# A change to a kernel

A Trainium2 kernel in Tile for eight cores. Each change is traced through the code before it is run; then its result is given, and at the end why.

## The inputs

From the reference program:

~~~python
D_MODEL = 1024
BATCH = 1
SEQ = 1024
DEPTH = 2
N_A_LAYERS = DEPTH // 2
N_B_LAYERS = DEPTH - N_A_LAYERS
A_KEY_DIM = 128
A_HEADS = D_MODEL // A_KEY_DIM
A_VAL_DIM = D_MODEL // A_HEADS
A_DK = A_HEADS * A_KEY_DIM
A_DV = A_HEADS * A_VAL_DIM
A_CHUNK = 64
B_HEAD_DIM = 128
B_HEADS = D_MODEL // B_HEAD_DIM
B_WIDTH = B_HEADS * B_HEAD_DIM
B_Q_BLOCK = 128
D_FF = ((8 * D_MODEL // 3 + 127) // 128) * 128
CONV_W = 3
EPS = 1e-6
NEG_INF = -1e30
kernel_name = "yoco_hgrn2_fox_adaln_convffn"
_drawn_inputs = setup_float32
def setup_float32(seed: int = 0) -> dict:
    key = jax.random.key(0)
    ks = jax.random.split(key, 20)
    f32 = jnp.float32
    D = D_MODEL
    def nrm(k, shape, scale):
        return jax.random.normal(k, shape, f32) * scale
    return {
        "x": nrm(ks[0], (BATCH, SEQ, D), 1.0),
        "c": nrm(ks[1], (BATCH, D), 1.0),
        "ada_w": nrm(ks[2], (DEPTH, D, 6 * D), 0.5 * D ** -0.5),
        "ada_b": nrm(ks[3], (DEPTH, 6 * D), 0.02),
        "a_w_in": nrm(ks[4], (N_A_LAYERS, D, 2 * A_DK + 2 * A_DV), D ** -0.5),
        "a_lb_logits": nrm(ks[5], (N_A_LAYERS + 1, A_DK), 0.1),
        "a_norm_g": 1.0 + nrm(ks[6], (N_A_LAYERS, A_VAL_DIM), 0.02),
        "a_w_out": nrm(ks[7], (N_A_LAYERS, A_DV, D), A_DV ** -0.5),
        "kv_ada_w": nrm(ks[8], (D, 2 * D), 0.5 * D ** -0.5),
        "kv_ada_b": nrm(ks[9], (2 * D,), 0.02),
        "kv_w": nrm(ks[10], (D, 2 * B_WIDTH + B_HEADS), D ** -0.5),
        "kv_b_f": 3.0 + nrm(ks[11], (B_HEADS,), 0.5),
        "k_norm_g": 1.0 + nrm(ks[12], (B_HEAD_DIM,), 0.02),
        "b_w_q": nrm(ks[13], (N_B_LAYERS, D, 2 * B_WIDTH), D ** -0.5),
        "q_norm_g": 1.0 + nrm(ks[14], (N_B_LAYERS, B_HEAD_DIM), 0.02),
        "b_w_out": nrm(ks[15], (N_B_LAYERS, B_WIDTH, D), B_WIDTH ** -0.5),
        "ffn_w_up": nrm(ks[16], (DEPTH, D, 2 * D_FF), D ** -0.5),
        "ffn_conv_w": nrm(ks[17], (DEPTH, CONV_W, 2 * D_FF), CONV_W ** -0.5),
        "ffn_conv_b": nrm(ks[18], (DEPTH, 2 * D_FF), 0.02),
        "ffn_w_down": nrm(ks[19], (DEPTH, D_FF, D), D_FF ** -0.5),
    }
def setup_float32(seed=0):
    import zlib
    import numpy as np
    out = dict(_drawn_inputs(seed))
    spreads = {}
    factors = {'a_lb_logits': 8.0,
     'a_norm_g': 8.0,
     'kv_ada_b': 8.0,
     'kv_b_f': 32.088,
     'k_norm_g': 40.232,
     'q_norm_g': 37.704,
     'ffn_conv_b': 7.241}
    for name, (base, spread) in spreads.items():
        noise = np.random.default_rng([zlib.crc32(name.encode()), seed]).standard_normal(out[name].shape)
        drawn = base * np.exp(spread * noise) if base else spread * noise
        out[name] = __import__('jax').numpy.asarray(drawn.astype(out[name].dtype))
    for name, factor in factors.items():
        out[name] = (out[name] * factor).astype(out[name].dtype)
    return out
def setup_inputs():
    return {k: jnp.asarray(v).astype(jnp.bfloat16) for k, v in setup_float32(0).items()}
~~~

## The kernel

This version passes the check below. Parts that the changes do not touch are left out, as marked.

~~~python
# ... lines 1 to 5 stand in the diff
from concourse import mybir
BF = mybir.dt.bfloat16
F32 = mybir.dt.float32
U8 = mybir.dt.uint8
A = mybir.ActivationFunctionType
O = mybir.AluOpType
AX = ("core_a", "core_b", "hbm")
GROUPS = [list(range(8))]
EPS = 1e-6
D = 1024
DFF = 2816
HS = DFF // 8
KT = [128, 128, 96]
CHUNKS = [(0, 512), (512, 512)]
C = 64
def input_shard_spec():
    return {
        "x": (None, None, AX),
        "c": (None, AX),
        "ada_w": (None, AX, None),
        "kv_ada_w": (AX, None),
        "a_lb_logits": (None, AX),
# ... lines 28 to 35 left out
class _Kernel:
    def __init__(self, tc, ins, outs, es):
        self.tc, self.nc, self.ins, self.out = tc, tc.nc, ins, outs[0]
        self.V, self.S, self.G, self.P, self.SP = (
            tc.nc.vector, tc.nc.scalar, tc.nc.gpsimd, tc.nc.tensor, tc.nc.sync)
        self.pid = tc.nc.sync.partition_id()
        self.cp = es.enter_context(tc.tile_pool(name="const", bufs=1))
        self.wp = es.enter_context(tc.tile_pool(name="work", bufs=2))
        self.pp = es.enter_context(tc.tile_pool(name="psum", bufs=1, space=bass.MemoryType.PSUM))
    def const(self, shape, dt, name):
        return self.cp.tile(shape, dt, name=name)
    def work(self, shape, dt, tag, bufs=2):
        return self.wp.tile(shape, dt, name=tag, tag=tag, bufs=bufs)
    def mm_tile(self, shape=(128, 512), dt=F32):
        return self.pp.tile(list(shape), dt, name="mm", tag="mm", bufs=6)
    def pt_tile(self, shape=(128, 512), dt=F32):
        return self.pp.tile(list(shape), dt, name="pt", tag="pt", bufs=2)
    def load(self, out, in_, after=None):
        d = self.SP.dma_start(out=out, in_=in_)
        if after is not None:
            self.tc.add_manual_dep(
                d.ins, after.ins.name,
                mybir.DependencyInfo(mybir.DependencyClass.Sync, mybir.DependencyReason.DATA),
                reason="pace the weight loads")
        return d
    def later(self, out, in_):
        self.queue.append((out, in_))
    def pump(self, after, n=1):
        for _ in range(min(n, len(self.queue))):
            self.load(*self.queue.pop(0), after)
    def exchange(self, dst, src, stream=None, **pattern):
        with self.tc.collective(replica_groups=GROUPS, shared_outs=[dst], sems=1, stream=stream) as cc:
            (sem,) = cc.sems
            inc = cc.remote_dma_broadcast_einops(dst, src, remote_sem=sem, **pattern)
            cc.wait_inc(sem, inc, acquire=[dst])
            self.in_turn(cc.last_trigger)
            return cc.last_trigger
    def behind(self, inst, earlier):
        self.tc.add_manual_dep(
            inst.ins, earlier.ins.name,
            mybir.DependencyInfo(mybir.DependencyClass.NoSync, mybir.DependencyReason.DATA),
            reason="order of issue")
    def in_turn(self, inst):
# ... lines 79 to 88 stand in the diff
        bf = ml_dtypes.bfloat16
        eye = np.eye(128)
        tabs = {}
        def table(name, arr, dt, npdt):
            t = self.const(list(arr.shape), dt, name)
            h = nc.inline_tensor(np.ascontiguousarray(arr.astype(npdt)), name="tab_" + name)
            tabs[name] = (t, h)
            return t
        self.ident = table("ident", eye, BF, bf)
        self.identf = table("identf", eye, F32, np.float32)
        q, k = np.arange(128)[:, None], np.arange(128)[None, :]
# ... lines 100 to 105 stand in the diff
        self.ones512 = self.const([128, 512], BF, "ones512")
        self.eps = self.const([128, 1], F32, "eps")
        G.memset(self.eps[:], EPS)
        self.lnhalf = self.const([128, 1], F32, "lnhalf")
        V.memset(self.lnhalf[:], math.log(0.5))
        self.nhalf = self.const([128, 8], F32, "nhalf")
        G.memset(self.nhalf[:], -0.5)
        self.rmask = self.const([128, 512], BF, "rmask")
        V.memset(self.ones[:], 1.0 / D)
        V.memset(self.onesn[:], 1.0 / 128)
        G.memset(self.onesf[:], -1.0)
        G.memset(self.ones512[:], 1.0)
# ... lines 118 to 151 stand in the diff
        for v in range(6, 12):
            self.later(self.ada(v), ins["ada_w"][1, :, (v - 6) * D:(v - 5) * D])
        for v in range(12, 14):
            self.later(self.ada(v), ins["kv_ada_w"][:, (v - 12) * D:(v - 11) * D])
# ... lines 156 to 179 stand in the diff
        V.tensor_scalar(lb[:, 0:1], lb[:, 3:4], -0.25, 0.25, op0=O.mult, op1=O.add)
        V.tensor_scalar(lb[:, 1:2], lb[:, 3:4], 0.25, 0.75, op0=O.mult, op1=O.add)
        V.tensor_scalar(lb[:, 2:3], lb[:, 3:4], 0.25, -0.25, op0=O.mult, op1=O.add)
        self.lb = lb
        self.ghalf = self.const([128, 1], F32, "ghalf")
        V.tensor_scalar(self.ghalf[:], self.vcol[:, 16:17], 0.5, None, op0=O.mult)
        self.qg = self.const([128, 1], F32, "qg")
        V.tensor_scalar(self.qg[:], self.vcol[:, 18:19], -(128.0 ** -0.5), None, op0=O.mult)
        self.state = self.const([128, 128], F32, "state")
        V.memset(self.state[:], 0.0)
        self.state0 = self.const([128, 128], BF, "state0")
        V.memset(self.state0[:], 0.0)
        self.sT = [self.const([128, 512], BF, f"sT{i}") for i in range(2)]
        for t in self.sT:
            V.memset(t[:], 0.0)
        self.kT = self.const([128, D], BF, "kT")
        self.vall = self.const([128, 8, 128], BF, "vall")
        self.cumF = self.const([128, D], F32, "cumF")
        self.halo = [[self.const([128, 2], BF, f"halo{l}_{i}") for i in range(6)] for l in range(2)]
    def modulation(self, vs):
        n = len(vs)
        ps = self.pt_tile((128, 8, n))
        for s in range(8):
            for i, v in enumerate(vs):
                self.P.matmul(ps[:, s, i:i + 1], lhsT=self.ada(v)[:, s * 128:(s + 1) * 128],
# ... lines 205 to 214 left out
    def queue_first(self):
        ins, pid = self.ins, self.pid
# ... lines 217 to 226 left out
        self.wup, self.wdn = [], []
# ... lines 228 to 231 left out
    def queue_ffn(self, l, buf):
        ins, pid = self.ins, self.pid
# ... lines 234 to 244 left out
    def queue_att(self, late):
        ins, pid = self.ins, self.pid
        self.wk = late[:, 0:1024].rearrange("p (k n) -> p k n", k=8)
# ... lines 248 to 250 left out
        self.bf = self.const([128, 1], BF, "bf")
# ... lines 252 to 256 left out
        for h in range(2):
            self.later(self.wq[:, :, h, :], r(ins["b_w_q"][0, :, bass.ds(pid * 128 + h * D, 128)]))
        self.later(self.wo[:], r(ins["b_w_out"][0, :, :]))
    def conv_cols(self):
        self.cwc = []
        for m in range(3):
            w = KT[m]
            ps = self.pt_tile((128, 16), BF)
            self.P.transpose(ps[0:w, :], self.cw[:, m * 128:m * 128 + w], self.ident[0:16, 0:16])
            t = self.const([128, 16], F32, f"cwc{m}")
            self.V.tensor_copy(t[0:w, :], ps[0:w, :])
            self.cwc.append(t)
    def x_in(self, c):
        t0, T = CHUNKS[c]
        ps = self.pt_tile((128, T), BF)
        for i in range(T // 128):
            self.P.transpose(ps[:, i * 128:(i + 1) * 128], self.xo[:, t0 // 128 + i, :], self.ident[:])
        self.V.tensor_copy(self.xr[:, t0:t0 + T], ps[:])
    def norm(self, c, mods):
        t0, T = CHUNKS[c]
        x = self.xr[:, t0:t0 + T]
        sq = self.work([128, T], BF, "sq")
        self.S.activation(sq[:], x, A.Square)
        nt = T // 128
        p1 = self.pt_tile((128, nt))
        for i in range(nt):
            self.P.matmul(p1[:, i:i + 1], lhsT=sq[:, i * 128:(i + 1) * 128], rhs=self.ones[:, 0:1], start=True, stop=True)
        ss = self.work([128, nt], F32, "ss")
# ... lines 285 to 306 stand in the diff
        for n, (sc, sh) in enumerate(mods):
            h = self.work([128, T], BF, "h")
            if n == 0:
                self.V.tensor_scalar(h[:], xn[:], self.modp[:, sc:sc + 1], self.mod[:, sh:sh + 1], op0=O.mult, op1=O.add)
            else:
                self.S.activation(h[:], xn[:], A.Identity, scale=self.modp[:, sc:sc + 1], bias=self.mod[:, sh:sh + 1])
            g = self.work([128, 8, T], BF, "gath", bufs=4)
            self.exchange(g[:], h[:], stream=f"c{c}", repeat="R p f -> S p R f")
            res.append(g)
        self.h[c] = res
    def proj(self, ps, w, h):
        last = None
# ... lines 319 to 331 stand in the diff
        V, S, G, P = self.V, self.S, self.G, self.P
# ... lines 333 to 447 stand in the diff
        return g
    def mix_out(self, c, w, gate):
        t0, T = CHUNKS[c]
        g = self.g[c]
        ps = self.mm_tile((128, T))
        self.proj(ps[:], lambda r: w[:, r, :], g)
        x = self.xr[:, t0:t0 + T]
        self.V.scalar_tensor_tensor(x, ps[:], self.mod[:, gate:gate + 1], x, op0=O.mult, op1=O.add)
    def ffn(self, c, l):
# ... lines 457 to 493 stand in the diff
            ps = [self.mm_tile((128, T)) for _ in range(4)]
            for ms in ((0, 1), (2,)):
                for s in range(4):
                    for m in ms:
                        w = KT[m]
# ... lines 499 to 510 stand in the diff
        self.exchange(rec[:], part[:], stream=f"c{c}", rearrange="R p S f -> S p R f")
        self.rec[c] = rec
    def ffn_add(self, c, gate):
        V = self.V
        t0, T = CHUNKS[c]
        rec = self.rec[c]
        a = rec[:, 0:4, :]
        V.tensor_tensor(a, rec[:, 0:4, :], rec[:, 4:8, :], op=O.add)
        b = rec[:, 0:2, :]
        V.tensor_tensor(b, rec[:, 0:2, :], rec[:, 2:4, :], op=O.add)
        d = self.work([128, T], F32, "xn")
        V.tensor_tensor(d[:], b[:, 0, :], b[:, 1, :], op=O.add)
        x = self.xr[:, t0:t0 + T]
        V.scalar_tensor_tensor(x, d[:], self.mod[:, gate:gate + 1], x, op0=O.mult, op1=O.add)
    def fox(self, c):
        V, S, G, P = self.V, self.S, self.G, self.P
# ... lines 527 to 537 stand in the diff
                vp = self.mm_tile((128, 2, 130))
            for r in range(8):
# ... lines 540 to 574 stand in the diff
        op = self.mm_tile((128, T))
        pr, dl, pts = {}, {}, {}
        def logits(i):
            gi = t0 // 128 + i
            nk = (gi + 1) * 128
            qs = qT[:, i * 128:(i + 1) * 128]
            ss = self.work([128, D], F32, "th")
            mx = self.work([128, 4], F32, "mx", bufs=3)
            low = 3.0e38
            for k0 in range(0, nk, 512):
                kw = min(512, nk - k0)
                sp_ = self.mm_tile((128, kw))
                P.matmul(sp_[:], lhsT=qs, rhs=self.kT[:, k0:k0 + kw], start=True, stop=k0 + kw < nk)
                if k0 + kw == nk:
                    P.matmul(sp_[:, kw - 128:kw], lhsT=self.ident[:], rhs=self.cpos[:], start=False, stop=True)
                col = mx[:, k0 // 512:k0 // 512 + 1]
                V.tensor_tensor_reduce(ss[:, k0:k0 + kw], sp_[:], self.cumF[:, k0:k0 + kw], 1.0, low, O.add, O.min,
                                       accum_out=col)
                low = col
            pr[i] = self.work([128, D], BF, "pr")
            S.activation(pr[i][:, 0:nk], ss[:, 0:nk], A.Exp, scale=-1.0, bias=low, accum_out=mx[:, 2:3])
            V.reciprocal(mx[:, 3:4], mx[:, 2:3])
            dl[i] = self.work([128, 128], BF, "dgl")
            V.tensor_scalar(dl[i][:], self.ident[:], mx[:, 3:4], 0.5, op0=O.mult, op1=O.mult)
        def flip(i):
            gi = t0 // 128 + i
            pts[i] = self.work([128, 8, 128], BF, "pT")
            for j in range(gi + 1):
                if j % 4 == 0:
                    pt = self.pt_tile((128, 4, 128))
                P.matmul(pt[:, j % 4, :], lhsT=pr[i][:, j * 128:(j + 1) * 128], rhs=dl[i][:], start=True, stop=True)
                if j % 4 == 3 or j == gi:
                    j0 = j // 4 * 4
                    (V.tensor_copy if j0 else S.copy)(pts[i][:, j0:j + 1, :], pt[:, 0:j + 1 - j0, :])
# ... lines 609 to 615 left out
        yield
        for i in range(nt):
            flip(i)
            if i + 2 < nt:
                logits(i + 2)
            yield
            values(i)
        og = self.work([128, T], BF, "og")
        V.scalar_tensor_tensor(og[:], tg[:], 1.0, op[:], op0=O.add, op1=O.mult)
        self.g[c] = self.gather_heads(c, og)
    def store(self, c):
        t0, T = CHUNKS[c]
        nt = T // 128
        xb = self.work([128, T], BF, "h")
        self.V.tensor_copy(xb[:], self.xr[:, t0:t0 + T])
        ps = self.pt_tile((128, T), BF)
        for i in range(nt):
            self.P.transpose(ps[:, i * 128:(i + 1) * 128], xb[:, i * 128:(i + 1) * 128], self.ident[:])
        xt = self.work([128, nt, 128], BF, "og")
        self.V.tensor_copy(xt[:].rearrange("p t d -> p (t d)"), ps[:])
        f = self.work([128, nt, 8, 128], BF, "gath", bufs=4)
        self.exchange(f[:], xt[:], stream=f"c{c}", repeat="R p t d -> S p t R d")
# ... lines 638 to 686 stand in the diff
        go(norm[1], 1)
        go(ffn[0], 1)
        go(norm[1], 1)
        go(ffn[0], 1)
        go(norm[1])
        go(ffn[0])
# ... lines 693 to 715 stand in the diff
        go(fox[1], 1)
# ... lines 717 to 727 stand in the diff
        go(norm[1], 1)
        go(ffn[0], 1)
        go(norm[1], 1)
# ... lines 731 to 737 stand in the diff
        go(ffn[1])
        self.ffn_add(1, 11)
        self.store(1)
~~~

## The check

Each version is built for the chip and then run in the instruction-level simulator with its race detector on. The run must end, and the outputs must be finite and agree with the reference within bounds. A version can fail by a data race, a semaphore race, a deadlock, NaN or inf, wrong values, a read of memory that it has not written, or a refusal by the build. The simulator fills memory that was never written with NaN and refuses most reads of bytes that still belong to an earlier tile. Tile gives a tile its slot at its first write; tiles of one tag take their slots in the order in which the code first writes them, while other ready work may be reordered; a deadlock over slots is found when the kernel is built.

## Change 1, to the kernel above

~~~diff
--- before.py
+++ after.py
@@ -1,5 +1,6 @@
 import math
 from contextlib import ExitStack
+from types import SimpleNamespace
 import ml_dtypes
 import numpy as np
 import concourse.bass as bass
@@ -79,10 +80,8 @@
         if self.pool_last is not None:
             self.behind(inst, self.pool_last)
         self.pool_last = inst
-    def table(self, name, after):
-        ld = self.S.preload_act_table_set(name)
-        self.behind(ld, after)
-        return ld
+    def logs(self):
+        self.S.preload_act_table_set("natural_log_exp_and_others")
     def setup(self):
         nc, ins, pid = self.nc, self.ins, self.pid
         V, S, G, P = self.V, self.S, self.G, self.P
@@ -100,6 +99,8 @@
         self.cpos = table("cpos", np.where(k <= q, 0.0, 1e30), BF, bf)
         s, c = np.arange(128)[:, None], np.arange(512)[None, :] % 128
         self.cmask = table("cmask", (s <= c) & (s // C == c // C), U8, np.uint8)
+        k, c = np.arange(4)[:, None], np.arange(512)[None, :]
+        self.pick = table("pick", k == c // 128, BF, bf)
         self.ones = self.const([128, 128], BF, "ones")
         self.onesn = self.const([128, 128], BF, "onesn")
         self.onesf = self.const([128, 128], F32, "onesf")
@@ -118,34 +119,34 @@
         G.memset(self.rmask[:], 1.0)
         G.memset(self.rmask[:].rearrange("p (n c) -> p n c", c=C)[:, :, 0:1], 0.0)
         self.queue, self.pool_last = [], None
-        self.load(tabs["ident"][0][:], tabs["ident"][1][:])
         xo = self.const([128, 8, 128], BF, "xo")
         xv = ins["x"][0, :, :].rearrange("(t p) d -> p t d", p=128)
-        self.load(xo[:, 0:4, :], xv[:, 0:4, :])
         ccol = self.const([128, 1], BF, "ccol")
         S.dma_start(out=ccol[:], in_=ins["c"][0:1, :].rearrange("o d -> d o"))
         adaa = self.cp.tile([128, 8704], BF, name="adaa", tag="adaa", bufs=1)
         adab = self.cp.tile([128, 6 * D], BF, name="adab", tag="adab", bufs=1)
         self.ada = lambda v: adaa[:, v * D:(v + 1) * D] if v < 8 else adab[:, (v - 8) * D:(v - 7) * D]
+        self.load(tabs["ident"][0][:], tabs["ident"][1][:])
+        self.load(xo[:, 0:4, :], xv[:, 0:4, :])
+        S.dma_start(out=adaa[:, 0:2 * D], in_=ins["ada_w"][0, :, 0:2 * D])
         vr = self.const([32, 128], BF, "vr")
         V.memset(vr[:], 0.0)
-        self.load(adaa[:, 0:2 * D], ins["ada_w"][0, :, 0:2 * D])
         self.load(vr[0:12, :], ins["ada_b"][:, :].rearrange("l (v d) -> (l v) d", d=D)[:, bass.ds(pid * 128, 128)])
+        self.load(vr[12:14, :], ins["kv_ada_b"][:].rearrange("(v d) -> v d", d=D)[:, bass.ds(pid * 128, 128)])
+        S.dma_start(out=vr[14:16, :], in_=ins["a_lb_logits"][:, :])
+        S.dma_start(out=vr[16:17, :], in_=ins["a_norm_g"][:, :])
+        S.dma_start(out=vr[17:18, :], in_=ins["k_norm_g"][:].rearrange("(o d) -> o d", o=1))
+        S.dma_start(out=vr[18:19, :], in_=ins["q_norm_g"][:, :])
+        self.load(tabs["identf"][0][:], tabs["identf"][1][:])
+        self.load(tabs["pick"][0][:], tabs["pick"][1][:])
         self.load(xo[:, 4:8, :], xv[:, 4:8, :])
-        S.dma_start(out=vr[14:16, :], in_=ins["a_lb_logits"][:, :])
         self.win = self.const([128, 8, 512], BF, "win")
         def win(j):
             return (self.win[:, :, j * 128:(j + 1) * 128],
                     ins["a_w_in"][0, :, bass.ds(pid * 128 + j * D, 128)].rearrange("(k p) n -> p k n", p=128))
-        self.load(vr[12:14, :], ins["kv_ada_b"][:].rearrange("(v d) -> v d", d=D)[:, bass.ds(pid * 128, 128)])
-        S.dma_start(out=vr[16:17, :], in_=ins["a_norm_g"][:, :])
-        S.dma_start(out=vr[17:18, :], in_=ins["k_norm_g"][:].rearrange("(o d) -> o d", o=1))
-        S.dma_start(out=vr[18:19, :], in_=ins["q_norm_g"][:, :])
-        self.later(*win(1))
-        self.later(*win(0))
-        self.later(*win(3))
-        self.later(*win(2))
-        for name in ("cmask", "identf", "cpos"):
+        for j in (1, 0, 3, 2):
+            self.later(*win(j))
+        for name in ("cmask", "cpos"):
             self.later(tabs[name][0][:], tabs[name][1][:])
         for v in range(2, 6):
             self.later(self.ada(v), ins["ada_w"][0, :, v * D:(v + 1) * D])
@@ -156,24 +157,30 @@
         self.xo = xo
         self.xr = self.const([128, D], F32, "xr")
         self.x_in(0)
-        self.norms = [self.norm(c, [(1, 0)]) for c in range(len(CHUNKS))]
-        next(self.norms[0])
+        first = self.norm(0, [(1, 0)])
+        next(first)
         self.pump(self.trigger, 3)
+        th = self.const([128, 2], F32, "cth")
         self.cact = self.const([128, 1], BF, "cact")
-        S.activation(self.cact[:], ccol[:], A.Silu)
+        S.activation(th[:, 0:1], ccol[:], A.Tanh, scale=0.5)
+        V.tensor_scalar(th[:, 1:2], ccol[:], 0.5, None, op0=O.mult)
+        V.scalar_tensor_tensor(self.cact[:], th[:, 0:1], 1.0, th[:, 1:2], op0=O.add, op1=O.mult)
+        self.mod = self.const([128, 14], F32, "mod")
+        self.modp = self.const([128, 14], F32, "modp")
         mods = self.modulation([0, 1])
         next(mods)
-        next(self.norms[0])
-        self.x_in(1)
-        next(self.norms[1])
-        self.pump(self.trigger, 1)
         vp = self.pt_tile((128, 32), BF)
         P.transpose(vp[:], vr[:], self.ident[0:32, 0:32])
         self.vcol = self.const([128, 32], F32, "vcol")
         V.tensor_copy(self.vcol[:], vp[:])
-        self.mod = self.const([128, 14], F32, "mod")
-        self.modp = self.const([128, 14], F32, "modp")
+        next(first)
         next(mods, None)
+        next(first, None)
+        self.x_in(1)
+        self.second = self.norm(1, [(1, 0)])
+        next(self.second)
+        self.pump(self.trigger, 1)
+        next(self.second)
         lb = self.const([128, 4], F32, "lb")
         V.tensor_tensor(lb[:, 3:4], self.vcol[:, 14:15], self.vcol[:, 15:16], op=O.subtract)
         S.activation(lb[:, 3:4], lb[:, 3:4], A.Tanh, scale=0.5)
@@ -285,22 +292,21 @@
         self.V.tensor_copy(ss[:], p1[:])
         s8 = self.work([128, 8, nt], F32, "s8")
         self.trigger = self.exchange(s8[:], ss[:], stream=f"c{c}", repeat="R p f -> S p R f")
+        yield
         rt = self.work([128, nt], F32, "rt")
         self.V.tensor_reduce(rt[:], s8[:].rearrange("p r f -> p f r"), axis=mybir.AxisListType.X, op=O.add)
-        self.V.tensor_scalar(rt[:], rt[:], EPS, None, op0=O.add)
+        self.in_turn(self.G.tensor_scalar(rt[:], rt[:], EPS, -0.5, op0=O.add, op1=O.pow))
         yield
-        self.in_turn(self.G.tensor_tensor(rt[:], rt[:], self.nhalf[:, 0:nt], op=O.pow))
-        yield
+        pr = self.pt_tile((nt, 128))
+        self.P.matmul(pr[:], lhsT=rt[:], rhs=self.identf[:], start=True, stop=True)
+        rh = self.work([nt, 2, 128], BF, "rh")
+        self.V.tensor_copy(rh[:, 0, :], pr[:])
+        self.V.tensor_tensor(rh[:, 1, :], pr[:], rh[:, 0, :], op=O.subtract)
         p2 = self.pt_tile((128, T))
-        rh = self.work([128, 2, nt], BF, "rh")
-        self.V.tensor_copy(rh[:, 0, :], rt[:])
-        self.V.tensor_tensor(rh[:, 1, :], rt[:], rh[:, 0, :], op=O.subtract)
-        dg = self.work([128, 2, nt, 128], BF, "dgr", bufs=1)
-        for j in range(2):
-            self.V.tensor_tensor(dg[:, j, :, :], self.ident[:].rearrange("p (o n) -> p o n", o=1).to_broadcast([128, nt, 128]),
-                                 rh[:, j, :].rearrange("p (n o) -> p n o", o=1).to_broadcast([128, nt, 128]), op=O.mult)
-        for j in range(2):
-            self.P.matmul(p2[:], lhsT=self.ones1[:], rhs=dg[:, j, :, :], start=(j == 0), stop=(j == 1))
+        for i in range(nt):
+            for j in range(2):
+                self.P.matmul(p2[:, i * 128:(i + 1) * 128], lhsT=self.pick[0:nt, i * 128:(i + 1) * 128], rhs=rh[:, j, :],
+                              start=(j == 0), stop=(j == 1))
         xn = self.work([128, T], F32, "xn")
         self.V.tensor_tensor(xn[:], x, p2[:], op=O.mult)
         res = []
@@ -319,13 +325,11 @@
         for r in range(8):
             last = self.P.matmul(ps, lhsT=w(r), rhs=h[:, r, :], start=(r == 0), stop=(r == 7))
         return last
-    def head_r(self, sq, T, table=None):
+    def head_r(self, sq, T):
         p2 = self.pt_tile((128, T))
         self.P.matmul(p2[:], lhsT=self.onesn[:], rhs=sq[:], start=True, stop=True)
-        r = self.work([128, T], F32, "r")
-        ln = self.S.activation(r[:], p2[:], A.Ln, bias=self.eps[:, 0:1])
-        if table is not None:
-            self.behind(ln, table)
+        r = self.work([128, T], F32, "r", bufs=3)
+        self.S.activation(r[:], p2[:], A.Ln, bias=self.eps[:, 0:1])
         self.S.activation(r[:], r[:], A.Exp, scale=-0.5)
         return r
     def hgrn(self, c):
@@ -333,115 +337,111 @@
         t0, T = CHUNKS[c]
         N, nt = T // C, T // 128
         (h,) = self.h[c]
-        fp = self.mm_tile((128, T))
-        self.first = self.proj(fp[:], lambda r: self.win[:, r, 128:256], h)
-        yield
+        M = SimpleNamespace()
+        fp, qp, gp, vp = (self.mm_tile((128, T)) for _ in range(4))
         t = self.work([128, D], F32, "th")[:, 0:T]
-        a0 = S.activation(t, fp[:], A.Tanh, scale=0.5)
-        lf = self.work([128, T], F32, "lf")
-        k = self.work([128, T], BF, "k")
-        b = self.work([128, T], F32, "b")
-        b3 = b[:].rearrange("p (n c) -> p n c", c=C)
-        dm, dl = t, lf[:]
-        def decay(after):
-            ld = self.table("natural_log_exp_and_others", after)
-            self.behind(S.activation(lf[:], t, A.Ln, scale=self.lb[:, 0:1], bias=self.lb[:, 1:2]), ld)
-            V.tensor_tensor_scan(b[:], self.rmask[:, 0:T], lf[:], 0.0, op0=O.mult, op1=O.add)
-            V.tensor_tensor(dl.rearrange("p (n c) -> p n c", c=C), b3[:, :, C - 1:C].to_broadcast([128, N, C]), b3,
-                            op=O.subtract)
-            V.tensor_scalar(k[:], t, self.lb[:, 2:3], self.lb[:, 0:1], op0=O.mult, op1=O.add)
-            V.tensor_tensor(dm.rearrange("p (n c) -> p n c", c=C), b3, b3[:, :, C // 2:C // 2 + 1].to_broadcast([128, N, C]),
-                            op=O.subtract)
-            return ld
-        if c == 0:
-            decay(a0)
-        yield
-        qp = self.mm_tile((128, T))
-        self.proj(qp[:], lambda r: self.win[:, r, 0:128], h)
-        yield
-        tq = self.work([128, T], F32, "r")
-        S.activation(tq[:], qp[:], A.Tanh, scale=0.5)
-        q = self.work([128, T], BF, "q")
-        V.scalar_tensor_tensor(q[:], tq[:], 1.0, qp[:], op0=O.add, op1=O.mult)
-        yield
-        gp = self.mm_tile((128, T))
-        self.proj(gp[:], lambda r: self.win[:, r, 384:512], h)
-        yield
+        lf, b = (self.work([128, T], F32, n) for n in ("lf", "b"))
+        k, q, gs = (self.work([128, T], BF, n) for n in ("k", "q", "gs"))
+        tq, tg = (self.work([128, T], F32, "r", bufs=3) for _ in range(2))
         e = [self.work([128, T], BF, f"e{i}", bufs=1) for i in range(4)]
         qi, ki, qx, ks = e
-        tg = self.work([128, T], F32, "r")
-        if c:
-            self.rms_table = decay(S.activation(tg[:], gp[:], A.Tanh, scale=0.5))
-        S.activation(e[3][:], dl, A.Exp)
-        V.tensor_tensor(ks[:], k[:], e[3][:], op=O.mult)
+        v, kst = (self.work([128, nt, 128], BF, n) for n in ("v", "kst"))
         dc = self.work([128, N], F32, "dc")
-        S.activation(dc[:], b3[:, :, C - 1], A.Exp)
-        S.activation(e[1][:], dm, A.Exp, scale=-1.0)
-        S.activation(e[0][:], dm, A.Exp, bias=self.lnhalf[:, 0:1])
-        V.tensor_tensor(ki[:], k[:], e[1][:], op=O.mult)
-        V.tensor_tensor(qi[:], q[:], e[0][:], op=O.mult)
-        S.activation(e[2][:], b[:], A.Exp, bias=self.lnhalf[:, 0:1])
-        if c == 0:
+        chunks = lambda ap: ap.rearrange("p (n c) -> p n c", c=C)
+        b3 = chunks(b[:])
+        def f_pe():
+            self.first = self.proj(fp[:], lambda r: self.win[:, r, 128:256], h)
+        def f_tanh():
+            S.activation(t, fp[:], A.Tanh, scale=0.5)
+        def f_log():
+            S.activation(lf[:], t, A.Ln, scale=self.lb[:, 0:1], bias=self.lb[:, 1:2])
+        def k_gate():
+            V.tensor_scalar(k[:], t, self.lb[:, 2:3], self.lb[:, 0:1], op0=O.mult, op1=O.add)
+        def scan():
+            V.tensor_tensor_scan(b[:], self.rmask[:, 0:T], lf[:], 0.0, op0=O.mult, op1=O.add)
+            V.tensor_tensor(chunks(lf[:]), b3[:, :, C - 1:C].to_broadcast([128, N, C]), b3, op=O.subtract)
+            V.tensor_tensor(chunks(t), b3, b3[:, :, C // 2:C // 2 + 1].to_broadcast([128, N, C]), op=O.subtract)
+        def q_pe():
+            self.proj(qp[:], lambda r: self.win[:, r, 0:128], h)
+        def q_tanh():
+            S.activation(tq[:], qp[:], A.Tanh, scale=0.5)
+        def q_gate():
+            V.scalar_tensor_tensor(q[:], tq[:], 1.0, qp[:], op0=O.add, op1=O.mult)
+        def g_pe():
+            self.proj(gp[:], lambda r: self.win[:, r, 384:512], h)
+        def g_tanh():
             S.activation(tg[:], gp[:], A.Tanh, scale=0.5)
-        yield
-        vp = self.mm_tile((128, T))
-        for i in range(nt):
-            for r in range(8):
-                P.matmul(vp[:, i * 128:(i + 1) * 128], lhsT=h[:, r, i * 128:(i + 1) * 128],
-                         rhs=self.win[:, r, 256:384], start=(r == 0), stop=(r == 7))
-        v = self.work([128, nt, 128], BF, "v")
-        S.activation(v[:].rearrange("p t d -> p (t d)"), vp[:], A.Identity)
-        yield
-        kp = self.pt_tile((128, T), BF)
-        for i in range(nt):
-            P.transpose(kp[:, i * 128:(i + 1) * 128], ks[:, i * 128:(i + 1) * 128], self.ident[:])
-        kst = self.work([128, nt, 128], BF, "kst")
-        V.tensor_copy(kst[:].rearrange("p t d -> p (t d)"), kp[:])
-        yield
-        ap = [self.mm_tile((128, nt, 128)) for _ in range(2)]
-        for n in range(N):
-            o = n % 2 * C
-            P.matmul(ap[n % 2][:, n // 2, :], lhsT=kst[o:o + C, n // 2, :], rhs=v[o:o + C, n // 2, :],
-                     start=True, stop=True)
-        sp = self.mm_tile((128, T))
-        for i in range(nt):
-            w = slice(i * 128, (i + 1) * 128)
-            P.matmul(sp[:, w], lhsT=ki[:, w], rhs=qi[:, w], start=True, stop=True)
-        sT = self.sT[c % 2]
-        st = []
-        for n in range(N):
-            st.append(self.prev_state if (c or n) else self.state0)
-            state = self.work([128, 128], F32, "state", bufs=4)
-            V.scalar_tensor_tensor(state[:], self.state[:], dc[:, n:n + 1], ap[n % 2][:, n // 2, :],
-                                   op0=O.mult, op1=O.add)
-            self.state = state
-            self.prev_state = self.work([128, 128], BF, "stb", bufs=9)
-            S.activation(self.prev_state[:], state[:], A.Identity)
-            if n == 0:
-                V.copy_predicated(sT[:, 0:T], self.cmask[:, 0:T], sp[:])
-            if n == 1:
-                V.tensor_tensor(qx[:], q[:], e[2][:], op=O.mult)
-            if n == 4:
-                gs = self.work([128, T], BF, "gs")
-                V.scalar_tensor_tensor(gs[:], tg[:], 1.0, gp[:], op0=O.add, op1=O.mult)
-        yield
-        op = self.mm_tile((128, T))
-        for i in range(nt):
-            w = slice(i * 128, (i + 1) * 128)
-            P.matmul(op[:, w], lhsT=v[:, i, :], rhs=sT[:, w], start=True, stop=False)
-            for n in (2 * i, 2 * i + 1):
-                P.matmul(op[:, n * C:(n + 1) * C], lhsT=st[n][:], rhs=qx[:, n * C:(n + 1) * C],
-                         start=False, stop=n % 2 == 1)
-            if i % 2:
-                yield
-        sq = self.work([128, T], BF, "sq")
-        S.activation(sq[:], op[:], A.Square)
-        r = self.head_r(sq, T, self.rms_table)
-        on = self.work([128, T], BF, "sg")
-        V.tensor_tensor(on[:], op[:], r[:], op=O.mult)
-        og = self.work([128, T], BF, "og")
-        V.scalar_tensor_tensor(og[:], on[:], self.ghalf[:, 0:1], gs[:], op0=O.mult, op1=O.mult)
-        self.g[c] = self.gather_heads(c, og)
+        def v_pe():
+            for i in range(nt):
+                for r in range(8):
+                    P.matmul(vp[:, i * 128:(i + 1) * 128], lhsT=h[:, r, i * 128:(i + 1) * 128],
+                             rhs=self.win[:, r, 256:384], start=(r == 0), stop=(r == 7))
+        def v_out():
+            S.activation(v[:].rearrange("p t d -> p (t d)"), vp[:], A.Identity)
+        def e_state():
+            S.activation(ks[:], lf[:], A.Exp)
+            S.activation(dc[:], b3[:, :, C - 1], A.Exp)
+            V.tensor_tensor(ks[:], k[:], ks[:], op=O.mult)
+        def e_pair():
+            S.activation(ki[:], t, A.Exp, scale=-1.0)
+            S.activation(qi[:], t, A.Exp, bias=self.lnhalf[:, 0:1])
+        def pair():
+            V.tensor_tensor(ki[:], k[:], ki[:], op=O.mult)
+            V.tensor_tensor(qi[:], q[:], qi[:], op=O.mult)
+        def e_cross():
+            S.activation(qx[:], b[:], A.Exp, bias=self.lnhalf[:, 0:1])
+        def flip():
+            kp = self.pt_tile((128, T), BF)
+            for i in range(nt):
+                P.transpose(kp[:, i * 128:(i + 1) * 128], ks[:, i * 128:(i + 1) * 128], self.ident[:])
+            V.tensor_copy(kst[:].rearrange("p t d -> p (t d)"), kp[:])
+        def products():
+            M.ap = [self.mm_tile((128, nt, 128)) for _ in range(2)]
+            for n in range(N):
+                o = n % 2 * C
+                P.matmul(M.ap[n % 2][:, n // 2, :], lhsT=kst[o:o + C, n // 2, :], rhs=v[o:o + C, n // 2, :],
+                         start=True, stop=True)
+            M.sp = self.mm_tile((128, T))
+            for i in range(nt):
+                w = slice(i * 128, (i + 1) * 128)
+                P.matmul(M.sp[:, w], lhsT=ki[:, w], rhs=qi[:, w], start=True, stop=True)
+        def states():
+            M.st = []
+            for n in range(N):
+                M.st.append(self.prev_state if (c or n) else self.state0)
+                state = self.work([128, 128], F32, "state", bufs=3)
+                V.scalar_tensor_tensor(state[:], self.state[:], dc[:, n:n + 1], M.ap[n % 2][:, n // 2, :],
+                                       op0=O.mult, op1=O.add)
+                self.state = state
+                self.prev_state = self.work([128, 128], BF, "stb", bufs=9)
+                S.activation(self.prev_state[:], state[:], A.Identity)
+                if n == 1:
+                    V.copy_predicated(self.sT[c][:, 0:T], self.cmask[:, 0:T], M.sp[:])
+                if n == 3:
+                    V.tensor_tensor(qx[:], q[:], qx[:], op=O.mult)
+                if n == 5:
+                    V.scalar_tensor_tensor(gs[:], tg[:], 1.0, gp[:], op0=O.add, op1=O.mult)
+        def outs(lo, hi):
+            if lo == 0:
+                M.op = self.mm_tile((128, T))
+            for i in range(lo, hi):
+                w = slice(i * 128, (i + 1) * 128)
+                P.matmul(M.op[:, w], lhsT=v[:, i, :], rhs=self.sT[c][:, w], start=True, stop=False)
+                for n in (2 * i, 2 * i + 1):
+                    P.matmul(M.op[:, n * C:(n + 1) * C], lhsT=M.st[n][:], rhs=qx[:, n * C:(n + 1) * C],
+                             start=False, stop=n % 2 == 1)
+        def rms():
+            sq = self.work([128, T], BF, "sq")
+            S.activation(sq[:], M.op[:], A.Square)
+            M.r = self.head_r(sq, T)
+        def send():
+            on = self.work([128, T], BF, "sg")
+            V.tensor_tensor(on[:], M.op[:], M.r[:], op=O.mult)
+            og = self.work([128, T], BF, "og")
+            V.scalar_tensor_tensor(og[:], on[:], self.ghalf[:, 0:1], gs[:], op0=O.mult, op1=O.mult)
+            self.g[c] = self.gather_heads(c, og)
+        M.__dict__.update({n: f for n, f in locals().items() if callable(f) and n not in ("chunks",)})
+        return M
     def gather_heads(self, c, og):
         g = self.work([128, 8, CHUNKS[c][1]], BF, "gath", bufs=4)
         self.exchange(g[:], og[:], stream=f"c{c}", repeat="R p f -> S p R f")
@@ -457,37 +457,38 @@
         V, S, G, P = self.V, self.S, self.G, self.P
         t0, T = CHUNKS[c]
         (h,) = self.h[c]
-        hid = []
-        for m in range(3):
+        hid, u = [], []
+        def glu(m):
             w = KT[m]
-            u = []
-            for gv in range(2):
-                ps = self.mm_tile((128, T))
-                self.pump(self.proj(ps[0:w, :], lambda r: self.wup[l][:, r, gv, m * 128:m * 128 + w], h))
-                ub = self.work([128, T + 2], BF, "ub", bufs=3)
-                hl = self.halo[l][m * 2 + gv]
-                if c == 0:
-                    V.memset(ub[0:w, 0:2], 0.0)
-                else:
-                    V.tensor_copy(ub[0:w, 0:2], hl[0:w, :])
-                S.activation(ub[0:w, 2:T + 2], ps[0:w, :], A.Identity)
-                if c + 1 < len(CHUNKS):
-                    V.tensor_copy(hl[0:w, :], ub[0:w, T:T + 2])
-                col = lambda j: self.cwc[m][0:w, (l * 2 + gv) * 4 + j:(l * 2 + gv) * 4 + j + 1]
-                a = self.work([128, T], BF, "ca", bufs=2)
-                V.tensor_scalar(a[0:w, :], ub[0:w, 2:T + 2], col(2), col(3), op0=O.mult, op1=O.add)
-                a2 = self.work([128, T], BF, "cb", bufs=2)
-                V.scalar_tensor_tensor(a2[0:w, :], ub[0:w, 1:T + 1], col(1), a[0:w, :], op0=O.mult, op1=O.add)
-                a3 = self.work([128, T], BF, "cc", bufs=3)
-                V.scalar_tensor_tensor(a3[0:w, :], ub[0:w, 0:T], col(0), a2[0:w, :], op0=O.mult, op1=O.add)
-                u.append(a3)
-                if gv == 0:
-                    yield
             sg = self.work([128, T], BF, "sg")
-            S.activation(sg[0:w, :], u[0][0:w, :], A.Silu)
+            S.activation(sg[0:w, :], u[2 * m][0:w, :], A.Silu)
             hd = self.work([128, T], BF, "hid", bufs=5)
-            V.tensor_tensor(hd[0:w, :], sg[0:w, :], u[1][0:w, :], op=O.mult)
+            V.tensor_tensor(hd[0:w, :], sg[0:w, :], u[2 * m + 1][0:w, :], op=O.mult)
             hid.append(hd)
+        for n in range(6):
+            m, gv = n // 2, n % 2
+            w = KT[m]
+            ps = self.mm_tile((128, T))
+            self.pump(self.proj(ps[0:w, :], lambda r: self.wup[l][:, r, gv, m * 128:m * 128 + w], h))
+            ub = self.work([128, T + 2], BF, "ub", bufs=3)
+            hl = self.halo[l][n]
+            if c == 0:
+                V.memset(ub[0:w, 0:2], 0.0)
+            else:
+                V.tensor_copy(ub[0:w, 0:2], hl[0:w, :])
+            S.activation(ub[0:w, 2:T + 2], ps[0:w, :], A.Identity)
+            col = lambda j: self.cwc[m][0:w, (l * 2 + gv) * 4 + j:(l * 2 + gv) * 4 + j + 1]
+            a = self.work([128, T], BF, "ca", bufs=2)
+            S.activation(a[0:w, :], ps[0:w, :], A.Identity, scale=col(2), bias=col(3))
+            if c + 1 < len(CHUNKS):
+                V.tensor_copy(hl[0:w, :], ub[0:w, T:T + 2])
+            a2 = self.work([128, T], BF, "cb", bufs=2)
+            V.scalar_tensor_tensor(a2[0:w, :], ub[0:w, 1:T + 1], col(1), a[0:w, :], op0=O.mult, op1=O.add)
+            a3 = self.work([128, T], BF, "cc", bufs=3)
+            V.scalar_tensor_tensor(a3[0:w, :], ub[0:w, 0:T], col(0), a2[0:w, :], op0=O.mult, op1=O.add)
+            u.append(a3)
+            if n in (2, 4):
+                glu(n // 2 - 1)
             yield
         part = self.work([128, 8, T], BF, "part", bufs=1)
         for s0 in (0, 4):
@@ -499,12 +500,11 @@
                         P.matmul(ps[s][:], lhsT=self.wdn[l][0:w, m, (s0 + s) * 128:(s0 + s + 1) * 128],
                                  rhs=hid[m][0:w, :], start=(m == 0), stop=(m == 2))
                 if ms == (0, 1):
+                    if s0 == 0:
+                        glu(2)
                     yield
             for s in range(4):
-                if s % 2:
-                    V.tensor_copy(part[:, s0 + s, :], ps[s][:])
-                else:
-                    S.activation(part[:, s0 + s, :], ps[s][:], A.Identity)
+                S.activation(part[:, s0 + s, :], ps[s][:], A.Identity)
             if s0 == 0:
                 yield
         rec = self.work([128, 8, T], BF, "rec", bufs=1)
@@ -527,11 +527,6 @@
         t0, T = CHUNKS[c]
         nt = T // 128
         hk, hq = self.h[c]
-        kp = self.mm_tile((128, T))
-        self.proj(kp[:], lambda r: self.wk[:, r, :], hk)
-        sqk = self.work([128, T], BF, "sq")
-        ld = self.table("natural_log_exp_and_others", S.activation(sqk[:], kp[:], A.Square))
-        yield
         z = self.work([128, nt], F32, "z")
         for i in range(nt):
             if i % 2 == 0:
@@ -540,35 +535,41 @@
                 P.matmul(vp[:, i % 2, 0:129], lhsT=hk[:, r, i * 128:(i + 1) * 128], rhs=self.wv[:, r, :],
                          start=(r == 0), stop=(r == 7))
             if i % 2 == 1:
+                V.tensor_copy(z[:, i - 1:i + 1], vp[:, :, 128])
                 S.activation(self.vall[:, t0 // 128 + i - 1:t0 // 128 + i + 1, :], vp[:, :, 0:128], A.Identity)
-                V.tensor_copy(z[:, i - 1:i + 1], vp[:, :, 128])
-                if i == 1:
-                    r_ = self.head_r(sqk, T, ld)
-                    V.scalar_tensor_tensor(self.kT[:, t0:t0 + T], kp[:], self.vcol[:, 17:18], r_[:], op0=O.mult, op1=O.mult)
+        self.logs()
         zn, za, sp = (self.work([128, nt], F32, n) for n in ("zn", "za", "sp"))
         V.tensor_scalar(zn[:], z[:], self.bf[:, 0:1], -1.0, op0=O.add, op1=O.mult)
         V.scalar_tensor_tensor(za[:], zn[:], -1.0, zn[:], op0=O.mult, op1=O.max)
         S.activation(za[:], za[:], A.Exp, scale=-1.0)
         S.activation(za[:], za[:], A.Ln, bias=1.0)
         V.scalar_tensor_tensor(sp[:], zn[:], 0.0, za[:], op0=O.max, op1=O.add)
+        dg = self.work([128, nt, 128], F32, "lf")
+        for i in range(nt):
+            V.tensor_scalar(dg[:, i, :], self.identf[:], sp[:, i:i + 1], None, op0=O.mult)
+        yield
+        kp = self.mm_tile((128, T))
+        self.proj(kp[:], lambda r: self.wk[:, r, :], hk)
+        sq = self.work([128, T], BF, "sq")
+        S.activation(sq[:], kp[:], A.Square)
         yield
         qp = self.mm_tile((128, T))
         self.proj(qp[:], lambda r: self.wq[:, r, 0, :], hq)
-        sqq = self.work([128, T], BF, "sq")
-        S.activation(sqq[:], qp[:], A.Square)
+        r = self.head_r(sq, T)
+        V.scalar_tensor_tensor(self.kT[:, t0:t0 + T], kp[:], self.vcol[:, 17:18], r[:], op0=O.mult, op1=O.mult)
         fp = self.pt_tile((128, T))
         for i in range(nt):
-            dg = self.work([128, 128], F32, "dg")
-            V.tensor_scalar(dg[:], self.identf[:], sp[:, i:i + 1], None, op0=O.mult)
-            P.matmul(fp[:, i * 128:(i + 1) * 128], lhsT=self.onesf[:], rhs=dg[:], start=True, stop=True)
+            P.matmul(fp[:, i * 128:(i + 1) * 128], lhsT=self.onesf[:], rhs=dg[:, i, :], start=True, stop=True)
         init = self.cumF[:, t0 - 1:t0] if t0 else 0.0
         V.tensor_tensor_scan(self.cumF[:, t0:t0 + T], self.ones512[:, 0:T], fp[:], init, op0=O.mult, op1=O.add)
-        r = self.head_r(sqq, T)
-        qT = self.work([128, T], BF, "q")
-        V.scalar_tensor_tensor(qT[:], qp[:], self.qg[:], r[:], op0=O.mult, op1=O.mult)
+        sq = self.work([128, T], BF, "sq")
+        S.activation(sq[:], qp[:], A.Square)
         yield
         gp = self.mm_tile((128, T))
         self.proj(gp[:], lambda r: self.wq[:, r, 1, :], hq)
+        r = self.head_r(sq, T)
+        qT = self.work([128, T], BF, "q")
+        V.scalar_tensor_tensor(qT[:], qp[:], self.qg[:], r[:], op0=O.mult, op1=O.mult)
         tg = self.work([128, T], BF, "gs")
         S.activation(tg[:], gp[:], A.Tanh, scale=0.5)
         yield
@@ -638,49 +639,77 @@
         self.SP.dma_start(out=self.out[0, t0:t0 + T, :].rearrange("(t p) d -> p t d", p=128),
                           in_=f[:].rearrange("p t r d -> p t (r d)"))
     def run(self):
-        with self.tc.manual_schedule(engines={mybir.EngineType.PE}):
+        E = mybir.EngineType
+        with self.tc.manual_schedule(engines={E.PE, E.Activation, E.DVE}):
             self.program()
     def program(self):
         self.h, self.g, self.rec = {}, {}, {}
-        self.ones1 = self.const([128, 128], BF, "ones1")
-        self.V.memset(self.ones1[:], 1.0)
         def go(gen, n=99):
             for _ in range(n):
                 if next(gen, self) is self:
                     break
         self.setup()
         self.queue_first()
-        go(self.norms[0])
-        self.pump(self.pool_last, 3)
-        go(self.norms[1])
-        a, b = mix = [self.hgrn(0), self.hgrn(1)]
-        go(a, 1)
-        self.pump(self.first, 12)
-        go(a, 6)
-        go(b, 1)
+        a = self.hgrn(0)
+        a.f_pe()
+        self.pump(self.first, 11)
+        a.f_tanh()
+        self.logs()
+        a.f_log()
+        a.k_gate()
+        go(self.second)
+        a.q_pe()
+        a.scan()
+        a.q_tanh()
+        a.g_pe()
+        a.e_state()
+        a.q_gate()
+        a.v_pe()
+        a.e_pair()
+        a.v_out()
+        a.flip()
+        a.pair()
+        a.e_cross()
+        a.g_tanh()
+        b = self.hgrn(1)
+        b.f_pe()
         self.pump(self.first, 20)
-        go(a, 1)
-        go(b, 1)
-        go(a, 1)
-        go(b, 1)
-        go(b, 2)
-        go(a, 1)
-        go(b, 1)
-        go(a, 1)
-        go(b, 1)
-        go(a)
+        b.f_tanh()
+        a.products()
+        a.states()
+        b.q_pe()
+        b.q_tanh()
+        b.k_gate()
+        b.q_gate()
+        b.g_pe()
+        b.g_tanh()
+        self.logs()
+        a.outs(0, 4)
+        b.v_pe()
+        a.rms()
+        b.f_log()
+        a.send()
+        b.scan()
+        b.v_out()
+        b.e_state()
+        b.e_pair()
+        b.e_cross()
         mods = self.modulation(list(range(2, 14)))
         go(mods, 1)
+        b.flip()
+        b.pair()
         self.conv_cols()
+        b.products()
+        b.states()
+        go(mods)
         self.queue_late()
-        go(b, 2)
-        go(mods)
         self.mix_out(0, self.wout, 2)
+        b.outs(0, 4)
         norm = [self.norm(c, [(4, 3)]) for c in range(2)]
         go(norm[0], 1)
-        go(b, 2)
+        b.rms()
         go(norm[0], 1)
-        go(b)
+        b.send()
         go(norm[0])
         self.mix_out(1, self.wout, 2)
         ffn = [self.ffn(c, 0) for c in range(2)]
@@ -693,23 +722,22 @@
         go(ffn[1], 2)
         self.ffn_add(0, 5)
         norm = [self.norm(c, [(13, 12), (7, 6)]) for c in range(2)]
-        go(ffn[1], 2)
         go(norm[0], 1)
         go(ffn[1], 1)
         go(norm[0], 1)
-        go(ffn[1], 2)
+        go(ffn[1], 1)
         go(norm[0])
         go(ffn[1])
         fox = [self.fox(c) for c in range(2)]
-        go(fox[0], 3)
+        go(fox[0], 2)
         self.ffn_add(1, 5)
         go(norm[1], 1)
         go(fox[0], 1)
         go(norm[1], 1)
-        go(fox[0], 2)
+        go(fox[0], 1)
         go(norm[1])
         go(fox[0])
-        go(fox[1], 2)
+        go(fox[1], 1)
         self.mix_out(0, self.wo, 8)
         norm = [self.norm(c, [(10, 9)]) for c in range(2)]
         go(norm[0], 1)
@@ -717,11 +745,11 @@
         go(norm[0], 1)
         go(fox[1], 1)
         go(norm[0])
+        go(fox[1], 2)
         ffn = [self.ffn(c, 1) for c in range(2)]
-        go(fox[1], 3)
-        for _ in range(2):
+        for _ in range(3):
+            go(fox[1], 1)
             go(ffn[0], 1)
-            go(fox[1], 1)
         go(fox[1])
         go(ffn[0], 3)
         self.mix_out(1, self.wo, 8)
@@ -731,7 +759,7 @@
         go(ffn[0], 1)
         go(norm[1])
         go(ffn[0])
-        go(ffn[1], 2)
+        go(ffn[1], 3)
         self.ffn_add(0, 11)
         go(ffn[1], 2)
         self.store(0)
~~~

### Trace

1. Hunks in the diff's order.
 - Import: `SimpleNamespace`. `table()` becomes `logs()`, a preload without `behind`.
 - Tables: `pick` [4,512] BF. The setup loads are reordered; `identf` and `pick` are loaded directly, and the queue starts with win 1,0,3,2, then cmask and cpos.
 - Setup: Silu of `ccol` becomes Tanh plus two DVE ops. Generators `first` and `self.second` replace `norms`.
 - `norm`: pow moves to `G.tensor_scalar`; the row broadcast goes through `pr`, `rh` [nt,2,128] and `pick`. Tags pt and rh.
 - `head_r`: tag `r` gets 3 buffers.
 - `hgrn`: closures; tags mm, r, e0..e3, state (4 to 3), stb.
 - `ffn`: `glu` is delayed, the tap `ca` moves to ACT, and all of `part` is written by ACT.
 - `fox`: z comes first; `dg` uses tag lf.
 - `run`: ACT and DVE are also scheduled by hand. `program`: new interleave and pump counts.

2. New names. `M.__dict__.update({n: f for n, f in locals().items() if callable(f) ...})`: do the methods reach M? The first iterable of a comprehension is evaluated in the enclosing function, so `locals()` holds f_pe through send. `M.ap`, `M.sp`, `M.op`, `M.r` and `M.st` are set by products, outs, rms and states before they are read. No printed line still uses `self.table`, `rms_table` or `ones1`. Closed.

3. `pick` arithmetic. `pr` is rt.T @ identf, [4,128] in fp32. `rh[:, 0, :]` is its bf16 head, and `rh[:, 1, :]` the remainder, with one PSUM input per DVE op. `lhsT=self.pick[0:nt, i*128:(i+1)*128]` is [4,128] with row i all ones, since k == c//128. So p2[:, i-th 128] equals row i of rh on every partition, for i=0 and for i=3. That is the broadcast that `xn = x * p2` needs.
 Do the four groups in one bank spoil each other? `start=(j == 0)` clears the bits of the bank, but the Trainium skill's PSUM page says that data stays, and group i-1 has finished its j=1 matmul before group i starts. MATMULs run in program order. Closed.
 `identf` and `pick` are written by `self.load(tabs[...])` ahead of the first norm.

4. Pow. `self.G.tensor_scalar(rt[:], rt[:], EPS, -0.5, op0=O.add, op1=O.pow)`: rt is SBUF, so the ban on GPSIMD access to PSUM is not met. Value (mean+eps)^-0.5, with immediates. The reduce before it is on DVE and the matmul after it on PE, so the dependences are cross-engine ones. `in_turn` puts it behind the exchange trigger, which it needs in any case. The skill does not say whether pow is limited on this form; the earlier code used pow on the same engine in a two-tensor form.

5. Setup order. `first` yields after its exchange, then after pow. `next(first)`, `next(first)`, `next(first, None)` runs all three parts. The last part reads modp and mod, and `next(mods, None)` stands before it. The mods matmuls read `cact`, written before: (tanh(c/2)+1)*c/2 is silu. vcol is copied before the mods are finished, and every vr load is traced before `P.transpose(vp[:], vr[:], ...)`. pt slots: mods holds one, vp takes the other and is copied out; pr comes after mods is evacuated, then p2. Two suffice.
 `self.second` takes two steps in setup and is finished by `go(self.second)` before `hgrn(1)` reads `self.h[1]`.

6. Pumps. Queue: 4 win, 2 tables, ada 2..5, ada 6..11, kv 2, so 18 before queue_first. Takes: 3 (win 1,0,3), 1 (win 2), 11 (cmask, cpos, ada 2..10), 20 (ada 11, kv 12 and 13, then up to 17 of queue_first). So cmask is loaded before a.states and all ada before `modulation(list(range(2, 14)))`. Before the change the pumps had room for 20 entries of queue_first, now for 17. Is an entry left out that conv_cols or mix_out reads? The lists in queue_first and queue_late are left out, so this cannot be settled; later entries go out at one per ffn projection.

7. Slots of hgrn, in code order on three hand-ordered engines. That order is itself a serial schedule, so a deadlock needs more live tiles than slots.
 mm, 6 slots: a.fp, qp, gp, vp; fp is released by f_tanh, qp by q_gate, vp by v_out. Then b.fp, ap0, ap1, sp beside a.gp: five live. After a.states, gp, ap and sp are done. b.gp, a.op, b.vp: three. In b.products: b.gp plus three. mix_out(0) comes after b.states. Closed.
 r, 3 slots: a.tq, a.tg, b.tq; b.tg follows a.q_gate, and a.rms follows a.states. Closed.

8. One-buffer tags e0..e3. Does b overwrite what a still reads? a.ks is last read by a.flip, and b.e_state is later. a.ki and a.qi are last read in a.products, and b.e_pair is later. a.qx is read in `a.outs(0, 4)`, and b.e_cross is later. The writer is ACT and the reader PE, ordered through tracked tile accesses. Closed.

9. In-place reuse. `lf` is overwritten by the chunk difference after the scan reads it, on DVE. `t` is overwritten at the end of scan, and its last old readers are f_log and k_gate; a runs f_log, k_gate, scan, and b runs k_gate, f_log, scan. `pair` needs q: q_gate precedes it for both. In states, n=1 masks sp, n=3 finishes qx, n=5 writes gs from tg and gp; outs and send come later.
 states: `state` has 3 slots and needs the previous and the new tile. `stb`, 9 slots: a writes 8, and stb7 stays for b's n=0; b writes 8 after a.outs released the rest. 1+8 = 9, exactly enough.

10. ffn. cc, 3 slots: n=0,1,2 give u0,u1,u2, and glu(0) frees two. n=3,4 give u2,u3,u4 = 3, and glu(1) frees two. n=5 leaves u4,u5, and glu(2) runs after the m=0,1 matmuls of s0=0. Is hid[2] read too early? `ms` (2,) follows glu(2), after the yield. Closed.
 `ca` reads ps[0:w] with scale col(2) and bias col(3), the same formula. The halo copy follows the ACT write of ub, and a2 and a3 read both parts of ub. `rec` and `part` have one buffer: ffn_add(0) precedes the end of ffn[1] in both layers.

11. fox. z is copied from vp column 128 before the loads of z are used. dg [128,4,128] fp32 is 2048 bytes, the size of lf. kp lives into the q stage, qp into the g stage: two mm tiles. Yields before logits remain four. fox[1] takes 1+1+1+2 = 5 steps, then three alternate with ffn[0], whose three projections each evacuate one mm tile; op and at most two sp_ fit beside them. gath: four norm outputs, and the heads' gather comes after the last reads of chunk 0.

12. Activation tables. Does an unordered preload matter? ACT is in code order and, by the Trainium skill's ScalarE page, a compiler pass puts a load before every activation that needs one. Values do not depend on `logs()`.

13. Space. r +2048, pick +1024, rh about +1000; dgr -2048, dg -1024, ones1 -256, state -512: a few hundred bytes. Skipped.

14. Weighing. No printed line yields a fault. The riskiest access is b's rewrite of the one-buffer e tiles, closed by `a.outs(0, 4)` standing before `b.e_cross()`. The shorter pump total and pow on `G.tensor_scalar` remain as unseen risks. The forecast is a pass.

Verdict before the run: it passes the check (chance of passing: 77 in 100).

### Result

The version was refused by the build.

~~~text
AssertionError: tensor_scalar on nc.gpsimd: op0=add and op1=pow must each be one of bypass, add, subtract, mult, max, min, is_equal, is_gt, is_ge, is_le, is_lt, the Pool engine's TENSOR_SCALAR op set (neuron-cc: NCC_IXCG966 "Instruction engine check failed (Pool)"; a bit-vector op pair is a Vector-engine-only form there, NCC_IBIR766). not_equal and the bit-vector ops run on nc.vector.tensor_scalar; divide, pow, mod and abs_max on neither engine's tensor_scalar
~~~

## Trying a fix

The message refuses an op pair: op0=add with op1=pow on nc.gpsimd's tensor_scalar, whose set has add but not pow; nc.vector's tensor_scalar refuses pow as well. The change set this off in norm, where it folded the addition of EPS and the power into `self.G.tensor_scalar(rt[:], rt[:], EPS, -0.5, op0=O.add, op1=O.pow)`. Step 4 only left this form open as a risk. The passing version did the addition on the Vector engine and the power by `self.G.tensor_tensor` with `self.nhalf`. A repair has to give the same (mean + EPS)^-0.5 in allowed forms. `nhalf`, [128, 8] of -0.5, is still allocated and filled in setup, so the two earlier instructions serve, placed in the stage that the change chose. No other printed line uses pow.

~~~diff
--- before.py
+++ after.py
@@ -296,5 +296,6 @@
         rt = self.work([128, nt], F32, "rt")
         self.V.tensor_reduce(rt[:], s8[:].rearrange("p r f -> p f r"), axis=mybir.AxisListType.X, op=O.add)
-        self.in_turn(self.G.tensor_scalar(rt[:], rt[:], EPS, -0.5, op0=O.add, op1=O.pow))
+        self.V.tensor_scalar(rt[:], rt[:], EPS, None, op0=O.add)
+        self.in_turn(self.G.tensor_tensor(rt[:], rt[:], self.nhalf[:, 0:nt], op=O.pow))
         yield
         pr = self.pt_tile((nt, 128))
~~~

Both restored forms were built and run in the passing version, and nt is 4 against the 8 columns of nhalf. The addition follows the reduce on the Vector engine, and the dependence on rt orders the power after it. No tile and no slot is added. The remaining risk is a fault that the early refusal hid: the SBUF total, which the trace skipped, the pick broadcast, or a slot order on the hand-scheduled engines. Chance of passing: 75 in 100.

The patched version passed the check.

The run confirms that the refused call was the only fault the check meets, and that no second one lay behind it; the patched version was not run on a chip. The patch cures the fault for the check. It gives up the fusion: the addition is a Vector instruction again, while the rest of the change stays. The addition alone could also go on `nc.gpsimd`, whose set has add; that was not run.

## Why change 1 failed

The deciding rule comes from the build's assertion: each instruction has its own op set, and both ops of a `tensor_scalar` on the Pool engine must belong to the set for that instruction, whatever the engine accepts elsewhere. Before the change the power took its exponents from a tensor through `self.G.tensor_tensor`, and the Vector engine's `tensor_scalar` had only the addition, so neither call put a power into a scalar form.

On a chip. The build refuses this version, so no program exists and nothing reaches a chip.

The trace in hindsight. Step 4 failed. It quoted the very call and checked memory, value and order, then leaned on "the earlier code used pow on the same engine in a two-tensor form", and step 14 demoted the point to an unseen risk. Step 14's "No printed line yields a fault" was false as well, since the refused call stands in the printed diff.

It was assumed that an op accepted by one instruction is likely to be accepted by another on the same engine. The code held a warning against that: it kept a whole `nhalf` tile of -0.5 only to feed a tensor exponent, and put the addition in a separate Vector instruction, although one `tensor_scalar` with two immediates would have been shorter. After the change no printed line read `nhalf` any more.

Step 3 worded one point loosely: it said that p2 "equals row i of rh", but row i of `rh` holds a head and a remainder, and p2 is their sum; the remainder is rounded to bf16 as well, so the sum is only close to the fp32 `pr`. The patched version keeps that code and passes, so it is no fault for the check.

To carry over. When a change puts an ALU op into a `tensor_scalar` on `nc.gpsimd`, alone or fused with another, check each op against that instruction's own set; pow accepted in the two-tensor form is no evidence for the scalar form, and the message rules it out on `nc.vector.tensor_scalar` too.
